# A change to a kernel

A Trainium2 kernel in raw Bass. Each change is traced through the code before it is run; then its result is given, and at the end why.

## The inputs

From the reference program:

~~~python
D_MODEL = 1024
BATCH = 1
SEQ = 2048
DEPTH = 1
DEC_BATCH = 8
DEC_SEQ = 4
PAST_LEN = 16384
PAGE_SIZE = 128
POOL_WIDTH = D_MODEL
POOL_WINDOWS = (2, 4, 8, 16)
N_POOL_GROUPS = len(POOL_WINDOWS)
POOL_GROUP_DIM = POOL_WIDTH // N_POOL_GROUPS
POOL_BUF = max(POOL_WINDOWS) - 1
RET_HEADS = 4
RET_QK_DIM = D_MODEL // RET_HEADS
RET_V_DIM = 2 * D_MODEL // RET_HEADS
RET_QK_WIDTH = RET_HEADS * RET_QK_DIM
RET_V_WIDTH = RET_HEADS * RET_V_DIM
RET_CHUNK = 128
ROPE_BASE = 10000.0
EPS = 1e-6
IN_WIDTHS = (POOL_WIDTH, POOL_WIDTH, RET_QK_WIDTH, RET_QK_WIDTH, RET_V_WIDTH, RET_V_WIDTH, 2 * D_MODEL)
IN_WIDTH = sum(IN_WIDTHS)
IN_SPLITS = tuple(int(s) for s in np.cumsum(IN_WIDTHS)[:-1])
kernel_name = "pool_retention_gated_hybrid_step"
_drawn_inputs = setup_inputs
def setup_inputs(seed: int = 0) -> dict:
    key = jax.random.key(seed)
    ks = jax.random.split(key, 16)
    f32 = jnp.float32
    nrm = jax.random.normal
    return {
        "x_prompt": nrm(ks[0], (BATCH, SEQ, D_MODEL), f32),
        "x_sample": nrm(ks[1], (DEC_BATCH, DEC_SEQ, D_MODEL), f32),
        "state_pool": nrm(ks[2], (DEPTH, DEC_BATCH, POOL_BUF, POOL_WIDTH), f32),
        "state_ret": 0.1 * nrm(ks[3], (DEPTH, DEC_BATCH, RET_HEADS, RET_QK_DIM, RET_V_DIM), f32),
        "g_norm": 1.0 + 0.02 * nrm(ks[4], (DEPTH, D_MODEL), f32),
        "w_in": nrm(ks[5], (DEPTH, D_MODEL, IN_WIDTH), f32) * D_MODEL ** -0.5,
        "b_gate": 0.02 * nrm(ks[6], (DEPTH, 2 * D_MODEL), f32),
        "w_pool_group": nrm(ks[7], (DEPTH, N_POOL_GROUPS, POOL_GROUP_DIM, POOL_GROUP_DIM), f32) * POOL_GROUP_DIM ** -0.5,
        "pool_scale": 1.0 + 0.02 * nrm(ks[8], (DEPTH, POOL_WIDTH), f32),
        "gn_ret": 1.0 + 0.02 * nrm(ks[9], (DEPTH, RET_V_WIDTH), f32),
        "w_branch_pool": nrm(ks[10], (DEPTH, POOL_WIDTH, D_MODEL), f32) * POOL_WIDTH ** -0.5,
        "w_branch_ret": nrm(ks[11], (DEPTH, RET_V_WIDTH, D_MODEL), f32) * RET_V_WIDTH ** -0.5,
        "w_out": nrm(ks[12], (DEPTH, D_MODEL, D_MODEL), f32) * D_MODEL ** -0.5,
        "g_final": 1.0 + 0.02 * nrm(ks[13], (D_MODEL,), f32),
    }
def setup_inputs(seed=0):
    import zlib
    import numpy as np
    out = dict(_drawn_inputs(seed))
    spreads = {}
    factors = {'b_gate': 8.0, 'pool_scale': 8.0, 'gn_ret': 8.0, 'g_final': 2.744}
    for name, (base, spread) in spreads.items():
        noise = np.random.default_rng([zlib.crc32(name.encode()), seed]).standard_normal(out[name].shape)
        drawn = base * np.exp(spread * noise) if base else spread * noise
        out[name] = __import__('jax').numpy.asarray(drawn.astype(out[name].dtype))
    for name, factor in factors.items():
        out[name] = (out[name] * factor).astype(out[name].dtype)
    return out
~~~

## The kernel

This version passes the check below. Parts that the changes do not touch are left out, as marked.

~~~python
from contextlib import ExitStack
import numpy as np
import concourse.bass as bass
from concourse import mybir
F32 = mybir.dt.float32
F32R = mybir.dt.float32r
ALU = mybir.AluOpType
ACT = mybir.ActivationFunctionType
P = 128
D = 1024
SEQ = 2048
T = 512
NB = SEQ // T
NT = T // P
KT = D // P
HEADS = 4
# ... lines 17 to 20 left out
GROUPS = 4
# ... lines 22 to 26 left out
S = SB * ST
# ... lines 28 to 64 left out
RAW = 4
# ... lines 66 to 68 left out
MIX0, MIX1, BR3A, MIX2, MIX3, BR3B, BP0, BP1, OUT0, OUT1 = 24, 26, 28, 32, 34, 36, 40, 48, 56, 64
# ... lines 70 to 74 left out
LAST_UNITS |= {first + KT - 1: (name, 4 * p + 4) for name, pair in (("bp", (BP0, BP1)), ("out", (OUT0, OUT1)))
# ... lines 76 to 81 left out
def shape_constants():
# ... lines 83 to 91 left out
    for h in range(HEADS):
        for i, scale in enumerate((g[h] ** (local + 1.0), g[h] ** -(local + 1.0) * DK ** -0.5)):
            for c, t in enumerate((cos, sin)):
                rope[h, i, :, :, c, :] = (t * scale[:, None]).T.reshape(P, NS, 2 * T).transpose(1, 0, 2)
# ... lines 96 to 145 left out
def build(nc, io):
    with ExitStack() as ctx:
        place = [16512]
# ... lines 149 to 162 left out
        history = at("history", [P, GROUPS, 2, 16])
# ... lines 164 to 179 left out
        place[0] = c_place
# ... lines 181 to 194 left out
        place[0] = r_x_place
        r_x.insert(0, at("r_x0", [P, KH, S]))
        place[0] = tmp_place
        tmp = [at("tmp0", [P, 2, T])]
        place[0] = tmp_place + 4 * 2 * (T + 16)
# ... lines 200 to 204 left out
        place[0] = tab_place
        tabs = at("tabs", [P, 2, 2 * T])
        place[0] = tab_place
        xs = [at("xs0", [P, 2, D])]
        place[0] = tmp_place
        xs.append(at("xs1", [P, 2, D]))
        place[0] = c_place
        xq = [at("xq0", [P, 4, 512]), at("xq1", [P, 4, 512])]
        place[0] = tmp_place
        xq.append(at("xq2", [P, 4, 512]))
        place[0] = turned_place
# ... lines 216 to 220 left out
        place[0] = out_place
        xs.append(at("xs2", [P, 2, D]))
        place[0] = wa_place
        sq_out = [at(f"sq_out{i}", [P, D]) for i in range(3)]
        place[0] = part_place
        sq_out.append(at("sq_out3", [P, D]))
        place[0] = raw_place + 4 * KT * 2 * P
# ... lines 228 to 232 left out
        place[0] = base
        mask = at("mask", [P, 512])
        qk_s, kt_s, v_s, z_in, z_lo, slot_places = ([] for _ in range(6))
        for s in range(2):
            slot_places.append(place[0])
            qk_s.append(at(f"qk_s{s}", [P, 2, 2, 2, T], F32R))
            kt_s.append(at(f"kt_s{s}", [P, NC, 2, 2, DK], F32R))
            v_s.append(at(f"v_s{s}", [P, NC, 2, 2, DV], F32R))
            z_place = place[0]
            if s == 0:
                pl_place = place[0]
            z_in.append(at(f"z_in{s}", [P, NT, T]))
            place[0] = z_place
            z_lo.append(at(f"z_lo{s}", [P, NT, T], F32R))
        place[0] += 8 * 1024
        b_raw_place = place[0]
        raw = at("raw", [P, RAW, 512])
        w_hi = at("w_hi", [P, RING, 512], F32R)
        w_lo = at("w_lo", [P, RING, 512], F32R)
        state_place = place[0]
        state = at("state", [P, HEADS, 2, DV])
        y_place = place[0]
        y = at("y", [P, KT, T])
        final_g = at("final_g", [P, D])
        stats = at("stats", [P, NT, 6])
        mean_var = at("mean_var", [P, NT, 2])
        var_eps = at("var_eps", [P, NT])
        inv_std = at("inv_std", [P, NT])
        norm_bias = at("norm_bias", [P, NT])
        out_eps = at("out_eps", [P, NT])
        out_inv = at("out_inv", [P, NT])
        sq_sum = at("sq_sum", [P, 2, NT])
        place[0] += 64
        st_place = place[0]
        st_hi = at("st_hi", [P, 2, DV], F32R)
        st_lo = at("st_lo", [P, 2, DV], F32R)
        sc_place = place[0]
        sc = at("sc", [P, NC, 512])
        sc_hi = at("sc_hi", [P, NC, 512], F32R)
        og_place = place[0]
        og_hi = at("og_hi", [P, NT, T], F32R)
        og = at("og", [P, NT, DV])
        b_end = place[0]
        place[0] = sc_place
        sc_lo = at("sc_lo", [P, NC, 512], F32R)
        place[0] = slot_places[0]
        pl_in = [at("pl_in", [P, 2, 2, T])]
        pl_hi = at("pl_hi", [P, 2, 2, T], F32R)
        zs = at("zs", [P, 2, 2, T])
        sg = at("sg", [P, 4, 2, T])
        assert place[0] <= slot_places[0] + 40 * 1024
        place[0] = slot_places[0]
        pl_lo = [at("pl_lo", [P, 2, 2, T], F32R)]
        place[0] = pl_place
        pl_in.append(at("pl_in1", [P, 2, 2, T]))
        place[0] = pl_place
        pl_lo.append(at("pl_lo1", [P, 2, 2, T], F32R))
        place[0] = slot_places[1]
        pg_hi = at("pg_hi", [P, KT, T], F32R)
        pg_lo = at("pg_lo", [P, KT, T], F32R)
        assert place[0] <= slot_places[1] + 40 * 1024
        place[0] = y_place
        m_lo = at("m_lo", [P, KT, T], F32R)
        place[0] = og_place
        m_hi = at("m_hi", [P, KT, T], F32R)
        assert place[0] <= b_end
        place[0] = z_place
# ... lines 300 to 306 left out
        place[0] = slot_places[0] + 16384
# ... lines 308 to 312 left out
        place[0] = slot_places[0] + 16384
# ... lines 314 to 333 left out
        place[0] = s_y_place
        s_y = at("s_y", [P, 2 * P])
        place[0] = s_z_place
        s_yp = at("s_yp", [P, 2 * P])
        s_final_g = at("s_final_g", [P, 2 * P])
        place[0] = st_place
        s_in_qkv = at("s_in_qkv", [P, 4, 2 * P])
        place[0] = st_place
# ... lines 342 to 354 left out
        place[0] = s_g_place
        s_g = at("s_g", [P, 2, 2 * P])
        place[0] = s_m_place
        s_m = at("s_m", [P, 2 * P])
        s_mt = at("s_mt", [P, 2, P])
        place[0] = base
        s_u = at("s_u", [P, 2 * P])
        s_z = at("s_z", [P, 2 * P])
        place[0] = state_place
        hist_rows = at("hist_rows", [16, D])
        place[0] = xo_place + 2 * 4 * D
        s_old = at("s_old", [SB * HIST, D])
        place[0] = state_place
# ... lines 368 to 371 left out
        place[0] = pl_place
        s_layer = [at(f"s_layer{i}", [P, 4, 2 * P]) for i in range(2)]
        place[0] = pl_place
        s_mix_w = [at(f"s_mix_w{i}", [P, 4, 2 * P]) for i in range(2)]
        place[0] = pl_place
        s_gates = [at(f"s_gates{i}", [P, 4, 2 * P]) for i in range(2)]
        place[0] = slot_places[0]
        s_bp = [at(f"s_bp{i}", [P, D]) for i in range(4)]
        place[0] = slot_places[0] + 24576
# ... lines 381 to 402 left out
        ident_in, consts_in, norm_b_in, fills = (
            sem("ident_in"), sem("consts_in"), sem("norm_b_in"), sem("fills"))
# ... lines 405 to 424 left out
        raw_in = [sem(f"raw_in{i}") for i in range(RAW)]
# ... lines 426 to 440 left out
        pg_hi_done, pg_lo_done, y_gated, bp_mm = sem("pg_hi_done"), sem("pg_lo_done"), sem("y_gated"), sem("bp_mm")
        m_gated, m_added, m_hi_done, m_lo_done = sem("m_gated"), sem("m_added"), sem("m_hi_done"), sem("m_lo_done")
        out_mm, xo_in, out_added, out_squared = sem("out_mm"), sem("xo_in"), sem("out_added"), sem("out_squared")
        out_var, out_pow, out_final, out_stored = sem("out_var"), sem("out_pow"), sem("out_final"), sem("out_stored")
        state_stored = sem("state_stored")
        out_weighed, out_scaled = sem("out_weighed"), sem("out_scaled")
        hist_mm, hist_copied = sem("hist_mm"), sem("hist_copied")
        s_head_in, s_br_in, s_yp_in, s_yp_out = sem("s_head_in"), sem("s_br_in"), sem("s_yp_in"), sem("s_yp_out")
        s_state_in, s_state_out = [[sem(f"s_state_{way}{i}") for i in range(2)] for way in ("in", "out")]
        s_old_in, s_layer_in, s_small_in, s_mix_in = sem("s_old_in"), sem("s_layer_in"), sem("s_small_in"), sem("s_mix_in")
        s_gates_in, s_final_in, s_bp_in = sem("s_gates_in"), sem("s_final_in"), sem("s_bp_in")
        s_out_in = [sem("s_out_in0"), sem("s_out_in1")]
        s_rest_out, s_y_out = sem("s_rest_out"), sem("s_y_out")
        seqs = range(SB)
        last = (HEADS - 1,)
        s_pow = Steps(sem("s_pow"), [], in_heads(["o"]), ["out"])
        s_mm = Steps(sem("s_mm"), [],
                     in_heads(["qk", "v", "qk_t", "scores", "cross0", "update0", "update1", "update2", "update3",
                               "cross1", "z", "update4", "update5", "update6", "update7", "og_t", "br"],
                              qk_t=((last, ["hist"]),), cross0=((last, ["u", "zp"]),), update3=((last, ["u_t"]),),
                              update7=((last, ["mix"]),), og_t=((last, ["pg_t", "gates"]),), br=((last, ["bp", "m_t"]),)),
                     ["out", "total"])
        s_act = Steps(sem("s_act"), [],
                      in_heads(["v_whole", "v_high", "k_high", "qk_t", "o1", "z_sig", "normed"],
                               o1=((last, ["u", "zp"]),), normed=((last, ["pg_t", "g", "m_t"]),)),
                      ["squared"])
        s_dve = Steps(sem("s_dve"), [],
                      in_heads([f"rope{k}" for k in range(6)] + ["k_low0", "k_low1", "v_low", "qm"]
                               + [f"km{q}" for q in range(4)] + ["masked"]
                               + [f"new{q}_{a}" for q in range(4) for a in range(2)] + [f"km{q}" for q in range(4, SB)]
                               + ["o", "stats", "mean_var", "var", "var_eps", "new4_0", "new4_1",
                                  "scale", "bias", "z_silu", "new5_0", "new5_1", "new6_0", "new6_1",
                                  "new7_0", "new7_1", "og", "og_t", "y"],
                               km3=((last, ["hist0", "hist1"]),),
                               new2_1=((last, ["zp"]),), new3_1=((last, ["u_t0", "u_t1"]),),
                               km7=((last, ["window0", "window1"]),),
                               new4_1=((last, ["window2", "window3"] + [f"pooled{g}" for g in range(GROUPS)]),),
                               og=((last, ["mix", "mixed"]),), og_t=((last, ["g"]),),
                               y=((last, ["y_gated", "m_gated", "m_added"]),)),
                      ["x", "var", "final"])
        def ride_place(j):
            what, i, part = JOBS[j]
            if what in ("q", "k", "v"):
                return i, {"q": 0, "k": 1, "v": 2}[what] + part
            if what == "z":
                return HEADS + i, part
            if what == "gate":
                return 2 * HEADS + 2 + i // HEADS, i % HEADS
            return 2 * HEADS + LAYERS.index(what), i
        def rides_copied(engine, j):
            if j >= RIDES:
                engine.wait_ge(r_copied, min(j, ALL - 1) - RIDES + 1)
        w_in = io["w_in"][0]
        gamma = gammas()
        last_h = NB * HEADS
        block = ctx.enter_context(nc.Block())
        def x_place(n):
            if n < PAIRS:
                return n, n % 2, n - 2
            return 0, 2, n - 1 if n > PAIRS else -1
        def xs_here(engine, n):
# ... lines 502 to 507 left out
        def x_operand_ready(engine, n, i):
            if n < PAIRS and i == S1T1:
                engine.wait_ge(x_s_dve, n + 1)
            elif n < PAIRS and i in X_SUM:
                engine.wait_ge(x_s_pool, 3 * n + (S2T2, S3T3, S4B22).index(i) + 1)
            elif i in (S1T1, S2T2):
                engine.wait_ge(x_s_dve, PAIRS + 2 * (n - PAIRS) + 2)
            elif i in X_SUM:
# ... lines 516 to 539 left out
        def tmp_free(engine, j):
# ... lines 541 to 546 left out
            elif kind(i) in ("q", "k"):
# ... lines 548 to 586 left out
        def _(sp):
# ... lines 588 to 628 left out
            def store(j):
# ... lines 630 to 637 left out
                for t in range(2):
# ... lines 639 to 645 left out
                    elif what == "z":
                        sp.wait_ge(z_mul, 2 * before(j, "z", "zp") + t + 1)
                        sp.dma_start(z_d[b, i, part], out).then_inc(c_stored[j % 2], 16)
                    elif what == "zp":
                        sp.wait_ge(z_mul, 2 * before(j, "z", "zp") + t + 1)
                        sp.dma_start(zp_d[b, i], out).then_inc(c_stored[j % 2], 16)
                    elif what == "u":
                        sp.wait_ge(pooled, 2 * before(j, "u") + t + 1)
                        sp.dma_start(pool_d[b, i], out).then_inc(c_stored[j % 2], 16)
                    elif what == "gate":
# ... lines 656 to 714 left out
            def load(u, out_cols, src):
                if u >= RAW:
                    sp.wait_ge(w_lo_done, u - RAW + 1)
                sp.dma_start(raw[:, u % RAW, 0:out_cols], src).then_inc(raw_in[u % RAW], 16)
            def unit(b, n):
                u = b * UB + n
                if n < MIX0 or BR3A <= n < MIX2 or BR3B <= n < BP0:
# ... lines 722 to 727 left out
                elif n < BP0:
                    g = [g for g in range(GROUPS) if MIX[g] <= n < MIX[g] + 2][0]
                    load(u, GW, io["w_pool_group"][0, g][rows(n - MIX[g]), :])
                else:
                    src = io["w_branch_pool"][0] if n < OUT0 else io["w_out"][0]
                    p, kt = (n - BP0) // KT % 2, (n - BP0) % KT
# ... lines 734 to 786 left out
            for n in range(RAW):
# ... lines 788 to 802 left out
            for n in range(RAW, LEAD):
# ... lines 804 to 846 left out
            def bp_loads(b, p):
                ahead(b, BP0 + p, BP0 + p + 1)
# ... lines 849 to 882 left out
            for b in range(NB):
# ... lines 884 to 906 left out
                ahead(b, MIX2, BP0)
# ... lines 908 to 912 left out
                for p in range(18, 32):
                    ahead(b, BP0 + p, BP0 + p + 1)
# ... lines 915 to 958 left out
            for p in range(18, 27):
                ahead(b, BP0 + p, BP0 + p + 1)
# ... lines 961 to 988 left out
        def _(pool):
            pool.memset(half[:], -0.5).then_inc(fills, 1)
            pool.memset(history[:], 0.0).then_inc(fills, 1)
            pool.wait_ge(fills, 1)
# ... lines 993 to 1067 left out
            for b in range(NB):
# ... lines 1069 to 1079 left out
                pool.memset(s_qm[:], 0.0).then_inc(fills, 1)
                if b + 1 == NB:
                    pool.wait_ge(state_stored, 16 * HEADS)
                    pool.memset(s_ext[:, :, :, 0:1], 0.0).then_inc(fills, 1)
# ... lines 1084 to 1092 left out
            pool.wait_ge(s_dve.sem, s_dve.done("tail", 0, "final"))
# ... lines 1094 to 1103 left out
        def _(pe):
# ... lines 1105 to 1141 left out
            def turn(j, q):
# ... lines 1143 to 1146 left out
                elif t == 0:
# ... lines 1148 to 1217 left out
            def scores(hb):
# ... lines 1219 to 1223 left out
                elif hb % HEADS:
                    pe.wait_ge(st_new, 4 * hb)
                elif b:
# ... lines 1227 to 1236 left out
            def update(hb, c):
# ... lines 1238 to 1241 left out
                elif score_bank(hb) == 4:
                    pe.wait_ge(st_new, 4 * hb)
                elif hb:
# ... lines 1245 to 1251 left out
            def output(hb, c):
# ... lines 1253 to 1262 left out
                elif h == 1 and c == 0:
# ... lines 1264 to 1314 left out
            def branch_pool(b, p):
# ... lines 1316 to 1322 left out
                for kt in range(KT):
                    if p == 0:
                        pe.wait_ge(pg_lo_done, KT * b + kt + 1)
                    columns_unit(b * UB + (BP0, BP1)[p] + kt, outs, pg_hi[:, kt, :], pg_lo[:, kt, :],
                                 kt == 0, kt == KT - 1, bp_mm)
                    sample_head(b, KT * p + kt)
            def project(b, p, kts):
# ... lines 1330 to 1337 left out
                for kt in kts:
# ... lines 1339 to 1349 left out
                    sample_head(b, 2 * KT + KT * p + kt)
            def project_by_tiles(b):
                pe.wait_ge(m_lo_done, KT * (b + 1))
                for i in range(NT):
# ... lines 1354 to 1361 left out
                    sample_head(b, 2 * KT + KT + KH + i)
# ... lines 1363 to 1371 left out
            def transposes(bank, src, tiles, at_tile=0):
                n = src.shape[0]
                for k in range(tiles):
# ... lines 1375 to 1407 left out
            def sample_head(h, k):
                final = h == HEADS - 1
# ... lines 1410 to 1419 left out
                if k == 6:
                    wait("head", h, "qk_t", s_act)
                    if final:
# ... lines 1423 to 1436 left out
                if k == 9:
                    pe.wait_ge(m_gated, KT * h + 4)
                    if final:
# ... lines 1440 to 1444 left out
                if k == 13 and final:
# ... lines 1446 to 1458 left out
                if k == 21 and final:
                    wait("head", h, f"pooled{GROUPS - 1}")
                    wait("head", h, "z_silu")
# ... lines 1462 to 1468 left out
                if k == 25:
# ... lines 1470 to 1475 left out
                    if final:
# ... lines 1477 to 1486 left out
                if k == 28 and final:
# ... lines 1488 to 1490 left out
                if k == 29 and final:
                    wait("head", h, "y")
                    for kt in range(KT):
                        mm = pe.transpose(banks[kt // 4][0:16, (kt % 4) * P:(kt % 4 + 1) * P],
                                          history[:, kt // 2, kt % 2, :], ident[:])
                        if kt % 4 == 3:
                            mm.then_inc(hist_mm, 1)
                if k == 30 and final:
# ... lines 1499 to 1542 left out
        def _(act):
# ... lines 1544 to 1593 left out
            def weight_high(n):
# ... lines 1595 to 1602 left out
                elif i == A12B21:
                    src = w_raw[:, j % 2, KH:KT, 0:P]
                elif i == S4B22:
# ... lines 1606 to 1611 left out
            def evict(j, i):
# ... lines 1613 to 1625 left out
                if i == A22T4:
                    act.wait_ge(product, PROD * j + i + 1)
                    if kind(j) == "gate":
                        d = 2 * JOBS[j][1]
                        c_free(act, j)
                        act.activation(c_out[:, j % 2, 1, 0, :], banks[bank][:], ACT.Sigmoid, bias=gate_b[:, d:d + 1])\
                            .then_inc(c21_done, 1)
                    elif kind(j) == "u":
# ... lines 1634 to 1638 left out
            def gate(j, t, e):
                act.wait_ge((c11_done, c12_done, None, c22_done)[2 * t + e], j + 1)
                d = 2 * JOBS[j][1] + e
                act.activation(c_out[:, j % 2, t, e, :], c_out[:, j % 2, t, e, :], ACT.Sigmoid, bias=gate_b[:, d:d + 1])\
# ... lines 1643 to 1651 left out
            def turn_high(j, q):
# ... lines 1653 to 1655 left out
                act.activation(turned[:, n % TURNED, 0].rearrange("p i d -> p (i d)"), banks[6 + q % 2][:], ACT.Copy,
                               scale=turn_scale(j)).then_inc(turn_hi, 1)
# ... lines 1658 to 1707 left out
            def high(u):
                if u >= NB * UB:
                    return
                act.wait_ge(raw_in[u % RAW], 16 * (u // RAW + 1))
# ... lines 1712 to 1715 left out
                act.activation(w_hi[:, u % RING, 0:width], raw[:, u % RAW, 0:width], ACT.Copy).then_inc(w_hi_done, 1)
# ... lines 1717 to 1719 left out
            def state_high(hb, c):
                if c:
                    act.wait_ge(st_new, 4 * hb + 2)
                    if hb >= HEADS:
                        act.wait_ge(o_mm, 4 * hb + 2)
                    elif hb:
                        act.wait_ge(o_mm, 4 * hb)
                else:
                    act.wait_ge(o_mm, 4 * hb)
                    act.wait_ge(st_new, 4 * (hb - HEADS) + 4)
                act.activation(st_hi[:], state[:, hb % HEADS], ACT.Copy).then_inc(st_hi_done, 1)
            def scores_high(hb, c):
                act.wait_ge(sc_masked, 2 * hb + c + 1)
                act.activation(sc_hi[:, c, :], sc[:, c, :], ACT.Copy).then_inc(sc_hi_done, 1)
            def normalize(hb, c):
# ... lines 1735 to 1737 left out
                for t in range(2):
                    i = 2 * c + t
                    act.activation(og[:, i, :], banks[out_bank(hb, c) + t][:], ACT.Identity, scale=inv_std[:, i:i + 1],
                                   bias=norm_bias[:, i:i + 1]).then_inc(normed, 1)
# ... lines 1742 to 1774 left out
            def sample_head(h, n):
                final = h == HEADS - 1
                if n == 3:
                    if h == 0:
                        act.sem_inc(s_act.sem, s_act.credit)
                    wait("head", h, "v", s_mm)
                    do(s_v_whole[:], banks[3][0:S, :], scale=s_c[0:S, h, 0:1])
                    do(s_v[:], banks[3][:], scale=s_c[:, h, 3:4])
                if n == 4:
                    wait("head", h, "rope5")
                    do(s_k[:], s_qk[:, 1].rearrange("p a f -> p (a f)"))
                if n == 5:
                    wait("head", h, "qk_t", s_mm)
                    do(s_qkt[:].rearrange("p s t -> p (s t)"), banks[4][:, 0:4 * S])
                if n == 10:
                    wait("head", h, "cross0", s_mm)
                    do(s_o[:], banks[0][:])
                if n == 11 and final:
                    wait("head", h, "zp", s_mm)
                    do(s_u[:], banks[1][:, 0:2 * P])
                    do(s_z[:], banks[1][:, 2 * P:4 * P], ACT.Sigmoid)
                if n == 19:
                    wait("head", h, "z", s_mm)
                    do(s_og[:], banks[3][:], ACT.Sigmoid)
                if n == 21:
                    wait("head", h, "bias")
                    do(s_o[:], s_o[:], ACT.Identity, scale=s_small[:, 3:4], bias=s_small[:, 4:5])
                if n == 22 and final:
                    wait("head", h, "mix", s_mm)
                    for i in range(2):
                        act.dma_start(s_gates[i][:], r_d[2 * HEADS + 2 + i]).then_inc(s_gates_in, 16)
                if n == 27:
                    wait("head", h, "update7", s_mm)
                if n == 27 and final:
                    wait("head", h, "pg_t", s_mm)
                    do(s_pgt[:].rearrange("p a t -> p (a t)"), banks[6][:, 0:2 * P])
                if n == 28 and final:
                    wait("head", h, "g")
                    do(s_g[:], s_g[:], ACT.Sigmoid)
                if n == 31 and final:
                    wait("head", h, "m_t", s_mm)
                    do(s_mt[:].rearrange("p a t -> p (a t)"), banks[7][:, 0:2 * P])
            def last_highs(b, first, n):
                for k in range(first, first + n):
                    high(b * UB + k + LEAD)
                    sample_head(b, k - BP0)
            scores_high(0, 0)
            scores_high(0, 1)
            all_turned_stored(act, ALL)
            act.wait_ge(r_stored, 16 * RIDES)
            for b in range(NB):
                for h in range(HEADS):
                    hb = b * HEADS + h
                    state_high(hb, 1)
                    if h:
                        og_high(hb - 1)
                    normalize(hb, 0)
                    if hb == 1:
                        for u in range(RAW, LEAD):
                            high(u)
                    if h:
                        highs(b, (h - 1) * UH, 4)
                    if h + 1 < HEADS:
                        scores_high(hb + 1, 0)
                        scores_high(hb + 1, 1)
                        if b:
                            state_high(hb + 1, 0)
                    if h:
                        highs(b, (h - 1) * UH + 4, 1)
                    normalize(hb, 1)
                    if hb == 0:
                        for u in range(RAW):
                            high(u)
                    if h + 1 == HEADS:
                        pooled_high(b, 0)
                        pooled_high(b, 1)
                    if h:
                        highs(b, (h - 1) * UH + 5, 3)
                og_high(hb)
                highs(b, MIX0, 4)
                mixed_high(b, 0)
                mixed_high(b, 1)
                pooled_high(b, 2)
                pooled_high(b, 3)
                highs(b, BR3A, 4)
                highs(b, MIX2, 4)
                mixed_high(b, 2)
                mixed_high(b, 3)
                highs(b, BR3B, 4)
                last_highs(b, BP0, KT)
                merged_high(b, 0)
                last_highs(b, BP1, KT)
                merged_high(b, 1)
# ... lines 1868 to 1871 left out
                if b + 1 < NB:
                    scores_high(hb + 1, 0)
                    scores_high(hb + 1, 1)
                    state_high(hb + 1, 0)
# ... lines 1876 to 1887 left out
            act.activation(xo[:, NT - 1, :], xo[:, NT - 1, :], ACT.Copy, scale=out_inv[:, NT - 1:NT]).then_inc(out_scaled, 1)
            wait("tail", 0, "final")
# ... lines 1890 to 1893 left out
        def _(dve):
# ... lines 1895 to 1988 left out
            def windows(j, t, first_step, end):
                sb, g = j // NJ, JOBS[j][1]
                n = win_steps(sb, g, t)
                for k in range(first_step, min(end, g + 2)):
                    if k == 0:
                        if t == 0:
                            dve.wait_ge(fills, 2)
# ... lines 1996 to 1999 left out
                            dve.tensor_copy(ext[:, 0, :, 0:16], history[:, g]).then_inc(win_step, 1)
# ... lines 2001 to 2012 left out
                           ALU.add, win_step)
                        continue
                    out = c_out[:, j % 2, t]
                    if t == 0:
                        c_free(dve, j)
                    else:
                        dve.tensor_copy(history[:, g], ext[:, 1, :, T:T + 16]).then_inc(win_step, 1)
                    first = sb == 0 and t == 0
                    dve.scalar_tensor_tensor(out=out, in0=src[:, :, 16:], scalar=1.0 / WINDOWS[g], in1=ext[:, t, :, 16:],
                                             op0=ALU.mult, op1=ALU.subtract)\
                        .then_inc(win_step if first else pooled, 1)
                    if first:
                        dve.wait_ge(win_step, n + g + 3)
                        tt(out[:, :, 0:16], src[:, :, 16:32], count[:, g], ALU.mult, win_step)
                        dve.wait_ge(win_step, n + g + 4)
                        tt(out[:, :, 0:16], out[:, :, 0:16], ext[:, 0, :, 16:32], ALU.subtract, pooled)
            def turn_low(j, q):
                n = 4 * before(j, "k", "v") + q
                turned_free(dve, n)
                dve.wait_ge(turn_hi, n + 1)
                dve.scalar_tensor_tensor(out=turned[:, n % TURNED, 1].rearrange("p i d -> p (i d)"),
                                         in0=banks[6 + q % 2][:], scalar=turn_scale(j),
                                         in1=turned[:, n % TURNED, 0].rearrange("p i d -> p (i d)").bitcast(F32),
                                         op0=ALU.mult, op1=ALU.subtract).then_inc(turn_lo, 1)
            def rope_low(j, t):
                dve.wait_ge(qk_hi_done, 2 * before(j, "q", "k") + t + 1)
                if kind(j) == "k":
                    dve.wait_ge(turn_mm, 4 * before(j, "k", "v") + 2 * t + 2)
                tt(c_low[:, j % 2, t], c_out[:, j % 2, t], qk_high[t][:].bitcast(F32), ALU.subtract, qk_lo_done)
            for n in range(2):
                x_variance(n)
                x_normalize(n)
                x_sums(n)
            for n in range(PAIRS):
                if 2 <= n + 1 < PAIRS:
                    x_normalize(n + 1)
                    x_sums(n + 1)
                if n + 2 < PAIRS:
                    x_variance(n + 2)
                for i in range(PROD):
                    x_low(n, i)
                    if n == PAIRS - 1 and i < SLOTS:
                        weight_low(i)
            dve.wait_ge(consts_in, 16 * 4)
            for j in range(ALL):
                for i in range(PROD):
                    evict(j, i)
                    if j and kind(j - 1) in ("k", "v") and 2 <= i < 6:
                        turn_low(j - 1, i - 2)
                    weight_low(PROD * j + i + SLOTS)
                    if j and kind(j - 1) in ("q", "k") and i < 2:
                        rope(j - 1, 1, (i,))
                    if j and kind(j - 1) == "u":
                        if i < 3:
                            windows(j - 1, 0, 2 + i, 3 + i)
                        else:
                            windows(j - 1, 1, i - 3, i - 2 if i < PROD - 1 else GROUPS + 1)
                    for t in range(2):
# ... lines 2071 to 2088 left out
            def low(u):
                if u >= NB * UB:
                    return
                n = u % UB
                width = GW if any(m <= n < m + 2 for m in MIX) else 512
                dve.wait_ge(w_hi_done, u + 1)
                tt(w_lo[:, u % RING, 0:width], raw[:, u % RAW, 0:width], w_hi[:, u % RING, 0:width].bitcast(F32),
                   ALU.subtract, w_lo_done)
            def lows(b, first, n):
                for k in range(first, first + n):
                    low(b * UB + k + LEAD)
            def mask_scores(hb, c):
                dve.wait_ge(sc_mm, 2 * hb + c + 1)
                if hb:
                    dve.wait_ge(o_mm, 4 * (hb - 1) + 2 * c + 2)
                tt(sc[:, c, :], banks[score_bank(hb) + c][:], mask[:], ALU.mult, sc_masked)
            def scores_low(hb, c):
                dve.wait_ge(sc_hi_done, 2 * hb + c + 1)
                tt(sc_lo[:, c, :], sc[:, c, :], sc_hi[:, c, :].bitcast(F32), ALU.subtract, sc_lo_done)
# ... lines 2108 to 2122 left out
            def state_low(hb, c):
                dve.wait_ge(st_hi_done, splits(hb, c) + 1)
                tt(st_lo[:], state[:, hb % HEADS], st_hi[:].bitcast(F32), ALU.subtract, st_lo_done)
# ... lines 2126 to 2189 left out
                    if c < 4:
                        dve.wait_ge(bp_mm, KT * b + d + 1)
                        dve.wait_ge(sg_arrived[d // 2], 16 * (2 * b + 2))
                        part = sg[:, d // 2, d % 2, :]
                        tt(part, banks[((0, 1, 6, 7), (2, 3, 4, 5))[p][c]][:], part, ALU.mult, m_gated)
                        dve.wait_ge(m_gated, KT * b + d + 1)
                        dve.wait_ge(y_gated, KT * b + d + 1)
                        tt(y[:, d, :], part, y[:, d, :], ALU.add, m_added)
                    if c:
                        dve.wait_ge(m_hi_done, KT * b + d)
                        tt(m_lo[:, d - 1, :], y[:, d - 1, :], m_hi[:, d - 1, :].bitcast(F32), ALU.subtract, m_lo_done)
            def residual_tile(b, p, i):
                w = slice(p * 512, (p + 1) * 512)
                dve.wait_ge(out_mm, KT * b + 4 * p + i + 1)
                tt(xo[:, i, w], banks[((0, 1, 6, 7), (2, 3, 4, 5))[p][i]][:], xo[:, i, w], ALU.add, out_added)
            def residual(b, p):
                dve.wait_ge(xo_in, 16 * NT * (b + 1))
                for i in range(NT):
                    residual_tile(b, p, i)
            def weigh(b, p, some):
                w = slice(p * 512, (p + 1) * 512)
                for i in some:
                    dve.wait_ge(out_squared, KT * b + NT * p + i + 1)
                    tt(xo[:, i, w], xo[:, i, w], final_g[:, w], ALU.mult, out_weighed)
            def out_variance(b):
                dve.wait_ge(out_squared, KT * (b + 1))
                dve.tensor_scalar(out_eps[:], sq_sum[:, 0], 1.0 / D, EPS, ALU.mult, ALU.add).then_inc(out_var, 1)
                dve.wait_ge(out_var, 2 * b + 1)
                dve.scalar_tensor_tensor(out=out_eps[:], in0=sq_sum[:, 1], scalar=1.0 / D, in1=out_eps[:],
                                         op0=ALU.mult, op1=ALU.add).then_inc(out_var, 1)
            def final(b):
                dve.wait_ge(out_pow, b + 1)
                for i in range(NT):
                    dve.scalar_tensor_tensor(out=xo[:, i, :], in0=xo[:, i, :], scalar=out_inv[:, i:i + 1],
                                             in1=final_g[:], op0=ALU.mult, op1=ALU.mult).then_inc(out_final, 1)
            def st(out, a, b_, op):
                dve.tensor_tensor(out, a, b_, op).then_inc(s_dve.sem, 1)
            def stt(out, in0, scalar, in1, op0, op1):
                dve.scalar_tensor_tensor(out=out, in0=in0, scalar=scalar, in1=in1, op0=op0, op1=op1)\
                    .then_inc(s_dve.sem, 1)
            def wait(part, h, name, steps=s_dve):
                dve.wait_ge(steps.sem, steps.done(part, h, name))
            def new_sample_state(h, q):
                wait("head", h, f"update{q}", s_mm)
                wait("head", h, f"cross{q // 4}", s_mm)
                for a in range(2):
                    own = s_in[q][:, a, :]
                    stt(own, own, float(gamma[h] ** ST), banks[(6, 4)[q // 4] + a][:], ALU.mult, ALU.add)
            def sample_rope(h):
                wait("head", h, "qk", s_mm)
                qk = banks[2][:].rearrange("p (s a f) -> p s a f", s=2, a=2)
                for k, (a, t) in enumerate(((0, s_cos), (1, s_sin), (0, s_sin), (1, s_cos))):
                    st(s_rot[:, k], qk[:, :, a, :], t[:], ALU.mult)
                wait("head", h, "rope3")
                st(s_qk[:, :, 0, :], s_rot[:, 0], s_rot[:, 1], ALU.subtract)
                st(s_qk[:, :, 1, :], s_rot[:, 2], s_rot[:, 3], ALU.add)
            def masked_keys(h, some):
                for q in some:
                    dve.tensor_scalar(s_km[:, q % 4, :], s_k[:].bitcast(F32), s_row[:, q:q + 1], None, ALU.mult)\
                        .then_inc(s_dve.sem, 1)
            def sample_windows(h, some):
                for g in some:
                    src, dst = (s_ext, s_wa, s_wb, s_wa)[g], (s_wa, s_wb)[g % 2]
# ... lines 2253 to 2256 left out
            def sample_head(h, n):
                final = h == HEADS - 1
# ... lines 2259 to 2272 left out
                if n == 6:
                    wait("head", h, "qk_t", s_act)
                    dve.wait_ge(fills, 2 + h + 1)
# ... lines 2276 to 2279 left out
                if n == 7:
                    if final:
                        dve.wait_ge(fills, 2 + NB + 1)
# ... lines 2283 to 2289 left out
                if 10 <= n < 14:
                    new_sample_state(h, n - 10)
                if n == 12 and final:
                    wait("head", h, "zp", s_act)
                    st(s_z[:], banks[1][:, 2 * P:4 * P], s_z[:], ALU.mult)
                if n == 14:
                    if final:
# ... lines 2297 to 2300 left out
                            dve.tensor_copy(own, new).then_inc(s_dve.sem, 1)
                    masked_keys(h, range(4, SB))
                if n == 17 and final:
                    sample_windows(h, range(2))
                if n == 18:
                    wait("head", h, "cross1", s_mm)
                    wait("head", h, "o1", s_act)
                    st(s_o[:], banks[2][:], s_o[:], ALU.add)
                    wait("head", h, "o")
                    dve.bn_stats(s_small[:, 8:14], s_o[:]).then_inc(s_dve.sem, 1)
                    wait("head", h, "stats")
                    dve.bn_aggr(s_small[:, 6:8], s_small[:, 8:14]).then_inc(s_dve.sem, 1)
                    wait("head", h, "mean_var")
                    st(s_small[:, 5:6], s_small[:, 7:8], s_c[:, h, 2:3], ALU.mult)
                    wait("head", h, "var")
                    dve.tensor_scalar(s_small[:, 0:1], s_small[:, 5:6], EPS, None, ALU.add).then_inc(s_dve.sem, 1)
                if n == 19:
                    new_sample_state(h, 4)
                    if final:
                        sample_windows(h, range(2, GROUPS))
                        for g in range(GROUPS):
                            k = slice(2 * g, 2 * g + 2)
                            wait("head", h, f"window{g}")
                            stt(s_pool[:, k], (s_wa, s_wb)[g % 2][:, k, :, 16:20], 1.0 / WINDOWS[g], s_ext[:, k, :, 16:20],
                                ALU.mult, ALU.subtract)
                if n == 20:
                    wait("head", h, "o", s_pow)
                    st(s_small[:, 3:4], s_small[:, 1:2], s_c[:, h, 1:2], ALU.mult)
                    wait("head", h, "scale")
                    stt(s_small[:, 4:5], s_small[:, 6:7], -1.0, s_small[:, 3:4], ALU.mult, ALU.mult)
                    wait("head", h, "z_sig", s_act)
                    st(s_og[:], banks[3][:], s_og[:], ALU.mult)
                    new_sample_state(h, 5)
                if n == 21:
                    new_sample_state(h, 6)
                if n == 22:
                    new_sample_state(h, 7)
                    wait("head", h, "normed", s_act)
                    wait("head", h, "z_silu")
                    st(s_og[:], s_o[:], s_og[:], ALU.mult)
                if n == 23 and final:
                    dve.wait_ge(s_small_in, 16 * 12)
                    wait("head", h, "mix", s_mm)
                    st(s_mix[:], banks[3][:, 0:2 * P], s_pool_s[:], ALU.mult)
                    wait("head", h, "mix")
                    st(s_mix[:], s_mix[:], s_z[:], ALU.mult)
                if n == 27:
                    wait("head", h, "og_t", s_mm)
                    st(s_ogt[:], banks[1][:, 0:4 * S].rearrange("p (k t) -> p k t", t=S),
                       ret_g[:, h, :].rearrange("p (k o) -> p k o", o=1).broadcast_to([P, 4, S]), ALU.mult)
                    if final:
                        wait("head", h, "gates", s_mm)
                        st(s_g[:].rearrange("p a c -> p (a c)"), banks[7][:], s_gate_b[:].rearrange("p a c -> p (a c)"), ALU.add)
                if n == 29:
                    wait("head", h, "br", s_mm)
                    if h:
                        dve.wait_ge(s_yp_in, 16 * h)
                        st(s_y[:], banks[0][:, 0:2 * P], s_yp[:], ALU.add)
                    else:
                        dve.tensor_copy(s_y[:], banks[0][:, 0:2 * P]).then_inc(s_dve.sem, 1)
                if n == 30 and final:
                    wait("head", h, "g", s_act)
                    wait("head", h, "y")
                    st(s_y[:], s_y[:], s_g[:, 1, :], ALU.mult)
                    wait("head", h, "bp", s_mm)
                    st(s_m[:], banks[6][:, 0:2 * P], s_g[:, 0, :], ALU.mult)
                    wait("head", h, "m_gated")
                    st(s_m[:], s_m[:], s_y[:], ALU.add)
                if n == 31 and final:
                    for k in range(2):
                        dve.wait_ge(hist_mm, k + 1)
                        dve.tensor_copy(hist_rows[:, k * 512:(k + 1) * 512], banks[k][0:16, :]).then_inc(hist_copied, 1)
            def last_lows(b, first, n):
                for k in range(first, first + n):
                    low(b * UB + k + LEAD)
                    sample_head(b, k - BP0)
            stored(dve, ALL - 2)
            all_turned_stored(dve, ALL)
            dve.wait_ge(b_consts_in, 16)
            mask_scores(0, 0)
            mask_scores(0, 1)
            scores_low(0, 0)
            scores_low(0, 1)
            for b in range(NB):
                for h in range(HEADS):
                    hb = b * HEADS + h
                    new_state(hb, 0)
                    statistics(hb, 0)
                    if h:
                        gate_og(hb - 1)
                    if b and h == 0:
                        out_variance(b - 1)
                    output_bias(hb, 0)
                    if hb == 1:
                        dve.wait_ge(b_consts_in, 32)
                    state_low(hb, 1)
                    new_state(hb, 1)
                    if b and h == 0:
                        final(b - 1)
                    if hb == 1:
                        for u in range(RAW, LEAD):
                            low(u)
                    if h:
                        lows(b, (h - 1) * UH, 4)
                        add_y(hb - 1, 0)
                    if h + 1 < HEADS:
                        mask_scores(hb + 1, 0)
                        mask_scores(hb + 1, 1)
                        scores_low(hb + 1, 0)
                        scores_low(hb + 1, 1)
                        if b:
                            state_low(hb + 1, 0)
                    statistics(hb, 1)
                    if h:
                        lows(b, (h - 1) * UH + 4, 1)
                    output_bias(hb, 1)
                    if hb == 0:
                        for u in range(RAW):
                            low(u)
                    if h + 1 == HEADS:
                        pooled_low(b, 0)
                        pooled_low(b, 1)
                    if h:
                        lows(b, (h - 1) * UH + 5, 3)
                        add_y(hb - 1, 1)
                gate_og(hb)
                lows(b, MIX0, 4)
                mix(b, 0)
                mix(b, 1)
                mixed_low(b, 0)
                mixed_low(b, 1)
                pooled_low(b, 2)
                pooled_low(b, 3)
                lows(b, BR3A, 4)
                add_y(hb, 0)
                gate_y(b, 0)
                gate_y(b, 1)
                lows(b, MIX2, 4)
                mix(b, 2)
                mix(b, 3)
                mixed_low(b, 2)
                mixed_low(b, 3)
                lows(b, BR3B, 4)
                add_y(hb, 1)
                gate_y(b, 2)
                gate_y(b, 3)
                last_lows(b, BP0, KT)
                merge(b, 0)
                last_lows(b, BP1, KT)
# ... lines 2450 to 2453 left out
                if b + 1 < NB:
                    mask_scores(hb + 1, 0)
                    mask_scores(hb + 1, 1)
                    scores_low(hb + 1, 0)
                    scores_low(hb + 1, 1)
                    state_low(hb + 1, 0)
                if b + 1 == NB:
                    weigh(b, 0, range(NT))
                    for k in range(4):
                        sample_head(b, OUT1 + 4 + k - BP0)
# ... lines 2464 to 2503 left out
~~~

## The check

Each version is built for the chip and then run in the instruction-level simulator with its race detector on. The run must end, and the outputs must be finite and agree with the reference within bounds. A version can fail by a data race, a semaphore race, a deadlock, NaN or inf, wrong values, a read of memory that it has not written, or a refusal by the build. The simulator fills memory that was never written with NaN and refuses most reads of bytes that still belong to an earlier tile. The race detector takes semaphore waits and drains, with what follows from them, as order. Queue order serves between TensorE's matmuls and transposes, except in the row-tile case below; on another engine it does not order a compute instruction's write after an earlier compute instruction's read, whatever the distance. It also counts as data races, when nothing orders them, two engines on one PSUM bank and 32-partition quadrant, reads included; two matmuls from different row tiles of one tiling mode into one bank and quadrant; and two Pool instructions in which different Q7 cores both read or both write the same 16 partitions, the cores being counted from each operand's start partition. A wait on an engine's compute instruction covers its earlier compute instructions. Most reads of SBUF or PSUM bytes last written under another tensor's name are refused, padding included.

## Change 1, to the kernel above

~~~diff
--- before.py
+++ after.py
@@ -2039,6 +2039,8 @@
                 if kind(j) == "k":
                     dve.wait_ge(turn_mm, 4 * before(j, "k", "v") + 2 * t + 2)
                 tt(c_low[:, j % 2, t], c_out[:, j % 2, t], qk_high[t][:].bitcast(F32), ALU.subtract, qk_lo_done)
+            dve.wait_ge(fills, 2)
+            dve.transpose(history[:].rearrange("p a b c -> p (a b c)")[:, 0:64].rearrange("p (a b) -> p a b", a=2), history[:].rearrange("p a b c -> p (a b c)")[:, 64:128].rearrange("p (a b) -> p a b", a=2)).then_inc(fills, 1)
             for n in range(2):
                 x_variance(n)
                 x_normalize(n)
~~~

### Trace

1. One hunk, on the VectorE queue ahead of the x loops. It adds `dve.wait_ge(fills, 2)` and one `dve.transpose` from flat columns 64:128 of `history` to columns 0:64, each viewed `[128, 2, 32]`. It also adds `.then_inc(fills, 1)`. Touched: the buffer `history` and the semaphore `fills`. No bank, loop or placement changes.

2. Operands. `history` is `at("history", [P, GROUPS, 2, 16])` with GROUPS = 4, so 4*2*16 = 128 fp32 elements per partition, and both slices lie inside it. Input and output are disjoint, both in SBUF, both starting at partition 0. The Trainium skill describes the VectorE transpose as independent 32x32 blocks going to SBUF; 128 partitions and 64 columns divide by 32. One SBUF input means no two-input quadrant hazard. Nothing printed makes the operands illegal, though the builder's own checks on a 3-D view are not shown.

3. Are the bytes read written yet? Pool runs `pool.memset(half[:], -0.5).then_inc(fills, 1)` (fills = 1), then `pool.memset(history[:], 0.0).then_inc(fills, 1)` (fills = 2). The new wait asks for 2, so both memsets have completed. The input is all zeros, and so is the output. The values in `history` are unchanged, which closes any question of wrong pooled history from the data itself.

4. Does the later reader see an ordered write? `windows` does `dve.tensor_copy(ext[:, 0, :, 0:16], history[:, g])` after `dve.wait_ge(fills, 2)`, which no longer covers the transpose. Between them lie the first x loops and the first products, where VectorE waits on results of other engines that in turn wait on later VectorE instructions (`x_s_dve`, `product`). A wait on a later VectorE instruction covers the earlier transpose. This access closes, and so does the later write of `history[:, g]`.

5. Now the counts of `fills`. Old schedule: 1 half, 2 history, then in the Pool loop `pool.memset(s_qm[:], 0.0).then_inc(fills, 1)` for b = 0, 1, 2, 3 giving 3, 4, 5, 6 (NB = 2048/512 = 4), and at b = 3 `pool.memset(s_ext[:, :, :, 0:1], 0.0).then_inc(fills, 1)` giving 7. VectorE's consumers agree: `dve.wait_ge(fills, 2 + h + 1)` asks 3, 4, 5, 6, and `dve.wait_ge(fills, 2 + NB + 1)` asks 7.

6. New schedule: the transpose makes 3, well before the block loop. The s_qm memsets make 4, 5, 6, 7, and s_ext makes 8. At h = 0, n = 6, VectorE waits for 3, already reached by its own transpose. At h = 1 it waits for 4, which is head 0's memset, not head 1's. At h = 3 it waits for 6, which is head 2's. The wait for 7 is met by the last s_qm memset, so the s_ext memset is not covered.

7. Does another wait restore the order for s_qm? At n = 6 the other printed wait is `wait("head", h, "qk_t", s_act)`. That follows ScalarE and TensorE through `qk_t`, rope and the loads; none of these printed steps waits on Pool's memset. The step `qm` in the VectorE list, directly after `v_low`, stands where lines 2276 to 2279 are left out; its name and the wait point to a write of the query into the zeroed `s_qm`. Pool's waits before the memset (lines 1069 to 1079) are left out, but they order Pool after others, not VectorE after this memset. So VectorE's access and Pool's memset of `s_qm` are unordered on head 0.

8. Could it rather be a semaphore race? The transpose waits for 2, so its increment is third after both Pool fills. Pool's next increment sits in the block loop, after preparatory work that depends on VectorE's later results. The increments then have one fixed order and each wait is met by one definite increment, only the wrong one. This is weaker than certain because lines 993 to 1067 are left out.

9. Weighing: no wait can starve, since counts only rise, so deadlock is out. Stale bytes or wrong values need Pool to run late, while the missing order exists on every schedule. The forecast is a data race on `s_qm` at head 0, with `s_ext` following at head 3; a semaphore race on `fills` is the nearest alternative.

Verdict before the run: it fails with a data race (chance of passing: 4 in 100).

### Result

The version failed with a data race.

~~~text
RaceCondition: Single-core race (core 0)
WRITE(s_qm_151) without proper synchronization with prior op WRITE(s_qm_151) which is Pool instruction #413, but this WRITE is only synchronized with Pool instructions through #412.
Prior Instruction I-3347 :  PL Memset wait:S[pg_lo_done]>=8 out=[dt.float32@s_qm_151_set:[[576, 128], [1, 576]]] mode=Const constant=0  update:S[fills]++1
Current Instruction I-27551 : DVE TensorCopy wait:S[fills]>=3 out=[dt.float32@s_qm_151_set:[[576, 128], [36, 16], [1, 4]]] in=[dt.float32@s_qkt_152_set:[[128, 128], [1, 64]]]  update:S[s_dve]++1
~~~

## Trying a fix

Steps 6 and 7 found it. The current VectorE TensorCopy into `s_qm` waits for `fills` >= 3, a count the transpose's own increment supplies, so the prior Pool Memset #413 stays uncovered. Removing that increment restores both `2 + h + 1` and `2 + NB + 1`.

~~~diff
--- before.py
+++ after.py
@@ -2041,5 +2041,5 @@
                 tt(c_low[:, j % 2, t], c_out[:, j % 2, t], qk_high[t][:].bitcast(F32), ALU.subtract, qk_lo_done)
             dve.wait_ge(fills, 2)
-            dve.transpose(history[:].rearrange("p a b c -> p (a b c)")[:, 0:64].rearrange("p (a b) -> p a b", a=2), history[:].rearrange("p a b c -> p (a b c)")[:, 64:128].rearrange("p (a b) -> p a b", a=2)).then_inc(fills, 1)
+            dve.transpose(history[:].rearrange("p a b c -> p (a b c)")[:, 0:64].rearrange("p (a b) -> p a b", a=2), history[:].rearrange("p a b c -> p (a b c)")[:, 64:128].rearrange("p (a b) -> p a b", a=2))
             for n in range(2):
                 x_variance(n)
~~~

The transpose and its wait stay, and `fills` again counts only Pool memsets: 3 to 6 for `s_qm`, 7 for `s_ext`. The risk is that the transpose has no semaphore of its own before `windows` reads `history`. Waits on later VectorE instructions in the x and product phases should cover it, and the failing run passed that read without a wait for count 3. A pass is expected. Chance of passing: 94 in 100.

The patched version passed the check.

The pass confirms that `fills` matches its printed targets again and that the `s_ext` wait for 7 hides no second fault; it was not run on a chip. The patch cures the fault and adds no wait. It gives up only the transpose's own completion count, so the later read of `history` rests on waits for later VectorE instructions, some in left-out lines; the check accepted that.

## Why change 1 failed

The rule that decides the case is that a wait proves only what its count implies; it comes from the code and the message. Before the change, every printed increment of `fills` came from a Pool memset, in one queue, so each absolute target of VectorE named one definite memset.

A chip could be harmed too: the engines run independently and synchronize only through semaphores, as the Trainium skill's architecture page says. A late memset could zero queries already copied into `s_qm`. Not run on a chip.

The trace in hindsight. Steps 5 to 7 decided it, and they hold. Step 7 inferred the VectorE write from the step name `qm`, with its lines left out; the message settles that as a TensorCopy from `s_qkt`. Step 8's doubt about a semaphore race is settled as to what was reported first. Step 4's order through the x phase rested partly on left-out lines; the patched version keeps the transpose with no count of its own and passed, which supports it. The second fault named, the `s_ext` wait for 7, was not reached in the failing run; the patched version drops the extra increment and lacks it.

To carry over. When an added instruction increments a semaphore that other code waits on by absolute count, recount every later wait on it: an extra increment that can arrive before such a wait is met lets it be met one producer early, and that is a fault for any access that needs the missed producer, unless that producer is ordered before the access in some other way.
